# A change to a kernel

A Trainium2 kernel in raw Bass. Each change is traced through the code before it is run; then its result is given, and at the end why.

## The inputs

From the reference program:

~~~python
D_MODEL = 1024
BATCH = 1
SEQ = 256
DEPTH = 2
MEM_LEN = 256
GRID_W = 64
CHUNK = 128
Q_BLOCK = 128
EPS = 1e-6
GM_GROUPS = 4
GM_GROUP_DIM = 128
GM_WIDTH = GM_GROUPS * GM_GROUP_DIM
HEAD_DIM = 64
N_Q_HEADS = 8
N_KV_HEADS = 2
Q_PER_KV = N_Q_HEADS // N_KV_HEADS
ATT_WIDTH = N_Q_HEADS * HEAD_DIM
KV_WIDTH = N_KV_HEADS * HEAD_DIM
ROPE_THETA = 10000.0
MIX_WIDTH = GM_WIDTH + ATT_WIDTH
IN_WIDTH = 2 * GM_WIDTH + ATT_WIDTH + 2 * KV_WIDTH
SPLITS = (GM_WIDTH, 2 * GM_WIDTH, 2 * GM_WIDTH + ATT_WIDTH, 2 * GM_WIDTH + ATT_WIDTH + KV_WIDTH)
X_HEADS = 4
X_HEAD_DIM = D_MODEL // X_HEADS
N_EXPERTS = 16
EC_FACTOR = 2
EXPERT_FF = 1024
RWKV_HEADS = 8
RWKV_HEAD_DIM = 64
RWKV_DIM = RWKV_HEADS * RWKV_HEAD_DIM
DECAY_LORA = 64
ICLR_LORA = 64
GATE_LORA = 128
LNX_EPS = 64e-5
MLA_HEADS = 8
QK_NOPE_DIM = 64
QK_ROPE_DIM = 32
V_HEAD_DIM = 64
Q_LORA_RANK = 256
KV_LORA_RANK = 128
NEG_INF = -1e30
FFN_DIM = 2816
CONV_WIDTH = 3
NORM_EPS = 1e-6
MAX_POS_OFFSET = 1024
def setup_inputs(seed=0):
    out = dict(first_inputs(seed))
    for name, value in second_inputs(seed + 1).items():
        if name != "x":
            out[name + "_2"] = value
    return out
def setup_inputs(seed=0):
    import zlib
    import numpy as np
    out = dict(_drawn_inputs(seed))
    spreads = {}
    factors = {'xattn_norm_g': 4.088,
     'attn_norm_2': 2.767,
     'iclr_base_2': 2.971,
     'lnx_w_2': 6.483,
     'lnx_b_2': 6.608,
     'q_norm_2': 8.0,
     'kv_norm_2': 7.12,
     'conv_b_2': 3.676,
     'final_norm_2': 7.883,
     'ffn_norm_2': 2.969}
    for name, (base, spread) in spreads.items():
        noise = np.random.default_rng([zlib.crc32(name.encode()), seed]).standard_normal(out[name].shape)
        drawn = base * np.exp(spread * noise) if base else spread * noise
        out[name] = jnp.asarray(drawn.astype(out[name].dtype))
    for name, factor in factors.items():
        out[name] = (out[name] * factor).astype(out[name].dtype)
    return out
~~~

## The kernel

This version passes the check below. Parts that the changes do not touch are left out, as marked.

~~~python
import math
import numpy as np
import concourse.bass as bass
from concourse import mybir
from concourse.alu_op_type import AluOpType as ALU
F32 = mybir.dt.float32
F32R = mybir.dt.float32r
I32 = mybir.dt.int32
ACT = mybir.ActivationFunctionType
AX = mybir.AxisListType
P = 128
D = 1024
KD = D // P
T = 256
NT = T // P
L = 2
EPS = 1e-6
BANK = 512
GM_W, GM_G = 512, 4
NQ, NKV, HD = 8, 2, 64
HEADS_QK = NQ + NKV
XH, XD = 4, 256
E, CAP, FF = 16, 32, 1024
RW = 512
PAIRS = RW // P
# ... lines 26 to 30 left out
QL, KVL, PE_D, NOPE = 256, 128, 32, 64
MH = 8
QKD = NOPE + PE_D
LAT = QL + KVL + PE_D
FFN = 2816
NF = FFN // P
# ... lines 37 to 52 left out
W_IN1, W_XK, W_OUT1, W_XQ, W_XV, W_XO = 0, 4, 6, 10, 12, 14
H_IN, H_OUT, H_XQ, H_XV, H_XO, HALVES1 = 0, 7, 11, 15, 19, 23
# ... lines 55 to 68 left out
    at = 0
# ... lines 70 to 81 left out
        at, width = CONST_COLS[name]
# ... lines 83 to 116 left out
def _layout(items):
    cols, at = {}, 0
    for name, width in items:
        cols[name] = (at, width)
# ... lines 121 to 129 left out
for late, cols in ((LATE1, PAR1), (LATE2, PAR2)):
# ... lines 131 to 165 left out
def group(name, pre=(), first=(), mid=(), second=(), post=()):
    GROUPS[name] = (pre, first, mid, second, post)
# ... lines 168 to 174 left out
    group(n, pre=[(n, c)])
# ... lines 176 to 187 left out
      first=[("h1_rstd", 1), ("k_rstd", 1), ("q_rstd", 1), ("v_rstd", 1), ("br_rstd", 1), ("h2_rstd", 1), ("h3_rstd", 1)],
# ... lines 189 to 191 left out
      first=[("h1_mean", 1), ("k_mean", 1), ("q_mean", 1), ("v_mean", 1), ("br_mean", 1), ("h2_mean", 1), ("h3_mean", 2)],
# ... lines 193 to 195 left out
      second=[("l_norm", 4)])
# ... lines 197 to 204 left out
      second=[("n1_T", 4), ("l_T", 2), ("n2_T", 4)])
group("norm_cols_a", first=[("h1_cols_a", KD), ("br_cols_a", KD), ("h2_cols_a", KD), ("h3_cols_a", 4)],
      second=[("n1_cols_a", KD), ("l_cols", 3), ("n2_cols_a", KD)])
group("norm_cols_d", first=[("h1_cols_d", KD), ("br_cols_d", KD), ("h2_cols_d", KD), ("h3_cols_d", 4)],
      second=[("n1_cols_d", KD), ("n1_whole", 1), ("n2_cols_d", KD)])
# ... lines 210 to 221 left out
group("gqa_dve_out", first=[("at_rows", 2)], second=[("o2_cols", 2)])
group("res_pe", first=[("out1_full", 4), ("out2_full", 4)], second=[("out3_full", 4), ("down_full", 4)])
group("x_act", first=[("x_routed_a", 2)])
group("x_dve", first=[("x_routed_d", 2)])
group("res_dve", first=[("x_mixed", 4), ("x_attended", 4)],
      mid=[("x_first", 2)], second=[("h_mixed", 4), ("h_ffn", 4)], post=[("y_final", 2)])
group("mem_pe", first=[("xq_full", 4), ("xv0_full", 2), ("xs_full", 2), ("xv1_full", 2), ("xpT_full", 4), ("xo_full", 4)])
group("mem_act", first=[("xq_cols", 4), ("xv0_rows", 2), ("xs_exp", NT * XH), ("xv1_rows", 2), ("xpT_a", 2), ("xo_cols_a", 4)])
group("memk_pe", first=[("xk_full", 4)])
group("memk_act", first=[("xk_cols", 3)])
group("memk_dve", first=[("xk0_cols", 1)])
group("mem_scale", first=[("xs_scale", 1)])
group("mem_dve", first=[("xs_max", 2), ("xp_rows", 2), ("xpT_d", 2), ("xo_cols_d", 4)])
# ... lines 235 to 241 left out
    group(n, first=[(n, E)])
# ... lines 243 to 246 left out
    group(n, second=[(n, c)])
group("rw_act", second=[("rw_scaled", 14), ("lora_in", 1), ("lora_sig", 8), ("decays", 3)])
group("rw_dve", second=[("mu_set", 1), ("rw_cols", 14), ("log_w", 1), ("log_c", 4), ("c_less", 1)])
for n, c in (("pair_in", 4), ("tok_T", 8), ("tok_a", 8), ("prod_full", 7), ("prod_masked", 9), ("inv_full", 11), ("inv_a", 5),
             ("inv_d", 6), ("u_full", 2), ("u_rows", 2), ("wu_full", 4), ("wu_a", 2), ("wu_d", 2), ("q_full", 2), ("q_set", 2),
             ("g_full", 1), ("g_set", 1), ("h_full", 1), ("h_set", 1), ("state_full", 2 * (NCH - 2)),
             ("state_set", 2 * (NCH - 2)), ("y_full", 2), ("y_cols", 2), ("gates_full", 2 * PAIRS), ("gates_sig", 2 * PAIRS),
# ... lines 254 to 260 stand in the diff
group("mem_hi", first=[("mem_hi", 1)])
group("mem_lo", first=[("mem_lo", 1), ("mem_whole", 1)])
group("parts_hi", first=[("w1_hi", HALVES1)], second=[("w2_hi", HALVES2), ("w_hi", 2 * NUP + NF // 2)])
group("parts_lo", first=[("w1_lo", HALVES1)], second=[("w2_lo", HALVES2), ("w_lo", 2 * NUP + NF // 2)])
group("mla_act", second=[("q2_rows", 4), ("kv2_rows", 8), ("qk2_cols_a", 4), ("merged_cols_a", 4)])
# ... lines 266 to 285 left out
    def at(self, signal, l, k=None):
        sem, base, per, at, n = self.of[signal]
        k = n if k is None else k
        return sem, l * per + (base + at) + k
    def prev(self, signal, l):
        sem, base, per, at, n = self.of[signal]
# ... lines 292 to 296 left out
def allocate(nc, ctx):
# ... lines 298 to 315 left out
    area_at = -(-nc.sbuf_base // 32) * 32
    m.area = sb("area", AREA)
    m.pos_i = sb("pos_i", NT, dt=I32)
    m.ps = ctx.enter_context(nc.psum_tensor("ps", [P, 8, BANK], F32))
# ... lines 320 to 322 left out
    m.at, m.prev = m.s.at, m.s.prev
    def const(name):
        at, width = CONST_COLS[name]
        return m.con[:, at:at + width]
    m.const = const
    m.ident = const("ident")
    def par(cols, name):
        at, width = cols[name]
# ... lines 331 to 345 left out
    m.memT = view(KD, T, at=0)
# ... lines 347 to 356 left out
    m.xqT, m.xv = view(KD, T, at=base), view(NT, D)
    m.xp, m.xpT = view(NT, XH, T), view(NT, XH, T)
# ... lines 359 to 364 left out
    m.mask, m.slots = view(T), view(T)
# ... lines 366 to 387 left out
    m.S = view(NCH - 2, PAIRS, HD, at=9536)
# ... lines 389 to 395 left out
    m.qmT = view(MH, T, at=after_lat + 5 * PAIRS * T)
    m.kmT = m.xn[:, :, :].rearrange("p t (h b) -> p (t h) b", b=T)
# ... lines 398 to 405 left out
    def over(name, base, at, *shape):
        return nc.alloc_sbuf_tensor_at(name, [P, *shape], F32R, offset=base + 4 * at)
    m.act_hi, m.act_lo = over("act_hi", area_at, 0, NF, T), over("act_lo", area_at, NF * T, NF, T)
    m.hi = over("slab_hi", area_at, 12288, 2, SLAB // 2)
    m.hT_hi1 = over("hT_hi1", area_at, 10240, KD, T)
    m.hT_hi = over("hT_hi", area_at, 16384, KD, T)
# ... lines 412 to 418 stand in the diff
    m.fin1 = view(D, at=7168)
    m.fin2 = m.hT[:, 0:4, :].rearrange("p k n -> p (k n)")
# ... lines 421 to 423 left out
def high(m, hi, lo, whole):
    return m.nc.scalar.activation(hi, whole, ACT.Copy)
def low(m, hi, lo, whole):
    return m.nc.vector.tensor_tensor(lo, whole, hi, ALU.subtract)
def act_high_columns(m, act, dst, gain, full, base, done, banks=range(4)):
    for b in banks:
        act.wait_ge(full, base + b + 1)
        for k in (2 * b, 2 * b + 1):
            m.nc.scalar.activation(dst[:, k, :], m.ps[:, b, (k % 2) * T:(k % 2 + 1) * T], ACT.Copy,
                                   scale=gain[:, k:k + 1]).then_inc(done, 1)
# ... lines 434 to 441 left out
        ins = m.nc.tensor.matmul(out, lhs[a], rhs[b], start=start and i == 0, stop=stop and i == 2)
# ... lines 443 to 445 left out
def act_squares(m, act, src, junk, sums, scale, done):
    for s, j, c in zip(src, junk, sums):
        m.nc.scalar.activation(j, s, ACT.Square, scale=scale, accum_out=c).then_inc(done, 1)
def pe_columns(m, src, full, banks=range(4), cols=lambda k: slice(k * P, (k + 1) * P), freed=None):
    for b in banks:
# ... lines 451 to 456 left out
        ins.then_inc(full, 1)
# ... lines 458 to 460 left out
def act_columns(m, act, dst, gain, full, base, done):
    for b in (0, 1):
        act.wait_ge(full, base + b + 1)
        for k in (2 * b, 2 * b + 1):
            m.nc.scalar.activation(dst[:, k, :], m.ps[:, b, (k % 2) * T:(k % 2 + 1) * T], ACT.Copy,
                                   scale=gain[:, k:k + 1]).then_inc(done, 1)
def dve_columns(m, dve, dst, gain, full, base, done):
    for b in (2, 3):
        dve.wait_ge(full, base + b + 1)
# ... lines 470 to 472 left out
def dve_scale_rows(m, dst, src, rstd, done):
    for t in range(NT):
        m.nc.vector.tensor_scalar(dst[:, t, :], src[:, t, :], rstd[:, t:t + 1], None, ALU.mult).then_inc(done, 1)
def pe_rows(m, pe, out, lhs, w, ks, k0, start, stop):
    ins = None
# ... lines 478 to 483 left out
    ins = None
    for i, k in enumerate(ks):
        ins = m.nc.tensor.matmul(out, w[:, k, c:c + P], rhs[:, k, :], start=i == 0, stop=i == len(ks) - 1)
    return ins
def sync_start(m, sp):
    for s in range(SLOTS):
        sp.sem_inc(m.free[s], 1)
    sp.dma_start(m.ident, m.d["consts"][:, 0:P]).then_inc(m.s("ident_loaded"), 16)
# ... lines 492 to 509 left out
    at = CONST_COLS["eps"][0] + eps
# ... lines 511 to 517 left out
    first, second, sums, out = m.stat[:, 0:2], m.stat[:, 2:4], m.stat[:, 66:68], m.stat[:, 64:66]
# ... lines 519 to 543 left out
def sync_first(m, sp, l):
# ... lines 545 to 557 left out
    for kh in range(2):
        ks = slice(4 * kh, 4 * kh + 4)
# ... lines 560 to 578 left out
    def into_slots(first, names, e, held, parts=2):
# ... lines 580 to 588 left out
    sp.wait_ge(*m.at("xo_full", l))
# ... lines 590 to 621 left out
    first, i = ((W_IN1, q // 2) if q < H_OUT else (W_OUT1, q - H_OUT) if q < H_XQ else
                (W_XQ, (q - H_XQ) // 2) if q < H_XV else (W_XV, (q - H_XV) // 2) if q < H_XO else (W_XO, q - H_XO))
# ... lines 624 to 630 left out
    at = IN_HALF[q] * size if first == W_IN1 else buffer * size if first == W_XV else 0
# ... lines 632 to 634 left out
XK_BANKS = (0, 7, 5, 5)
def score_bank(t):
    return 4 * (1 - t)
def tensor_first(m, pe, l):
    nc, ps, at = m.nc, m.ps, m.at
    mm = nc.tensor.matmul
# ... lines 641 to 644 left out
        return m.free[PLAN1[i].slot]
    def parts(q, n):
# ... lines 647 to 653 stand in the diff
                next_columns()
            if j < 2:
# ... lines 656 to 661 stand in the diff
                    if release:
                        free_released(start)
                if kh == 1:
                    ins.then_inc(m.s(full), 1)
            if j == 0:
                ins.then_inc(m.s("half_used"), 1)
            release.append(first + j)
    columns = (m.hT_hi1, m.hT_lo)
# ... lines 670 to 686 stand in the diff
    def next_columns(ready, done, halves, cols=lambda k: slice(k * P, (k + 1) * P)):
        for half in halves:
            pe.wait_ge(*at(ready, l, 2 * half + 2))
            pe_columns(m, m.x, m.s(done), (2 * half, 2 * half + 1), cols)
    if l == 0:
        pe.wait_ge(*at("ident_loaded", 0))
    for half in range(2):
        x_ready(m, pe, l, half)
        pe_columns(m, m.x, m.s("h1_T"), (2 * half, 2 * half + 1))
    def qk_columns(b):
        for i in range(2):
            for t in range(NT):
                if b < 2:
                    h = 2 * (2 * b + i)
                    src = m.rot[:, t, h:h + 2, :].rearrange("p a b -> p (a b)")
                else:
                    src = m.kd[:, t, i].rearrange("p a b -> p (a b)")
# ... lines 704 to 736 left out
    def scores(t):
# ... lines 738 to 766 left out
    memory_keys(0)
# ... lines 768 to 770 left out
    scores(1)
# ... lines 772 to 774 left out
    for t in range(NT):
        for g in range(GM_G):
            ins = mm(ps[:, 5 + t, g * P:(g + 1) * P], w_s[:, g * P:(g + 1) * P], m.vg[:, t, g * P:(g + 1) * P],
                     start=True, stop=True)
# ... lines 779 to 800 stand in the diff
                    start, ins = exact(m, ps[:, 4 + i, c * T:(c + 1) * T], [a[:, k, c * P:(c + 1) * P] for a in w],
                                       [a[:, k, :] for a in columns], k == 0, k == KD - 1)
                    if release:
                        free_released(start)
            ins.then_inc(m.s("xq_full"), 1)
        release.append(W_XQ + j)
    def memory_values(j):
        if j == 0:
            pe.wait_ge(*at("mem_hi", l))
            pe.wait_ge(*at("mem_lo", l))
        for half in range(2):
            w = parts(H_XV + 2 * j + half, BANK)
# ... lines 813 to 818 stand in the diff
                        free_released(start)
                if half == 1:
                    ins.then_inc(m.s(f"xv{j}_full"), 1)
            if half == 0:
                ins.then_inc(m.s("half_used"), 1)
        release.append(W_XV + j)
    memory_values(0)
    pe.wait_ge(*at("xq_cols", l))
    for t in range(NT):
        for h in range(XH):
            for k in range(2):
                ins = mm(ps[:, 4 + 2 * t + h // 2, (h % 2) * T:(h % 2 + 1) * T], m.xqT[:, 2 * h + k, t * P:(t + 1) * P],
                         m.xkT[:, 2 * h + k, :], start=k == 0, stop=k == 1)
# ... lines 832 to 851 stand in the diff
        if c % 2:
            ins.then_inc(m.s("xo_full"), 1)
    into_residual(W_XO, H_XO, "xo_cols_d", 2, "out2_full", lambda: next_columns("x_attended", "h3_T", (0,), expert_cols))
    tensor_experts(m, pe, l, release, free_released, next_columns)
def tensor_experts(m, pe, l, release, free_released, next_columns):
    nc, ps, at, s = m.nc, m.ps, m.at, m.s
    mm = nc.tensor.matmul
    router = m.par1("router")
    def into_sums(nh, t):
        mm(ps[:, 4 + 2 * nh + t, :], m.ident, m.x[:, t, nh * BANK:(nh + 1) * BANK], start=True, stop=False, skip_group_check=True)
    for half in range(2):
# ... lines 863 to 877 left out
        ins = mm(ps[:, 5, t * E:(t + 1) * E], m.router_rows[:, t * P:(t + 1) * P], m.const("expert_sum"), start=True, stop=True)
# ... lines 879 to 882 left out
        ins = nc.tensor.transpose(ps[0:E, 0, t * P:(t + 1) * P], m.aff[:, t, :], m.ident)
# ... lines 884 to 888 left out
        ins = nc.tensor.transpose(ps[:, 1, t * E:(t + 1) * E], m.slots[0:E, t * P:(t + 1) * P], m.ident[0:E, 0:E])
# ... lines 890 to 910 left out
    def expert(e, first=False, second=False, third=False, last=False):
# ... lines 912 to 958 left out
        for half in range(2):
# ... lines 960 to 968 left out
        for nh in range(2):
            pe.wait_ge(m.s("dn_rows_a" if nh == 0 else "dn_rows_d"), n)
            for t in range(NT):
                ins = mm(ps[:, 4 + 2 * nh + t, :], m.pick[:, t * P:(t + 1) * P], m.dn[:, nh, :], start=False, stop=True,
                         skip_group_check=True)
# ... lines 974 to 980 left out
    expert(0, first=True)
    expert(1, second=True)
# ... lines 983 to 993 left out
S_MAX, S_SUM, S_INV = 128, 144, 160
# ... lines 995 to 998 left out
def scalar_first(m, act, l):
    nc, ps, at, s = m.nc, m.ps, m.at, m.s
    go = nc.scalar.activation
    col = lambda c: m.stat[:, c:c + 1]
    def high_columns(dst, src, gain):
        return go(dst, src, ACT.Copy, scale=gain)
    def memory_keys(b):
        act.wait_ge(*at("xk_full", l, b + 1))
        go(m.xkT[:, 2 * b:2 * b + 2, :], two(ps[:, XK_BANKS[b], :]), ACT.Copy).then_inc(s("xk_cols"), 1)
    def split(q, *buffer_used):
        i, *half = half1(m, q)
        landed1(m, act, l, i)
        if buffer_used:
            act.wait_ge(*at(buffer_used[0], l, *buffer_used[1:]))
        high(m, *half).then_inc(s("w1_hi"), 1)
# ... lines 1014 to 1024 left out
    def squares(q0, n, t, b, done):
        act.wait_ge(*at("q_rows" if n == BANK else "k_rows", l, t + 1))
        go(m.qk_sq[:, t, q0:q0 + n], ps[:, b + t, 0:n], ACT.Square, scale=col(64 + t)).then_inc(s(done), 1)
    def gelu(dst, full, b, done):
        for t in range(NT):
            act.wait_ge(*at(full, l, t + 1))
            go(dst[:, t, :], ps[:, b + t, :], ACT.Gelu_apprx_tanh, scale=col(64 + t)).then_inc(s(done), 1)
# ... lines 1032 to 1045 left out
    for b in range(2):
        act.wait_ge(*at("qk_T", l, b + 1))
        go(m.qT[:, 2 * b:2 * b + 2, :], two(ps[:, 4 + b, :]), ACT.Copy).then_inc(s("q_cols"), 1)
# ... lines 1049 to 1052 left out
    for t in range(NT):
# ... lines 1054 to 1056 left out
        for j in range(NQ):
            h = 4 * (j // 2 % 2) + 2 * (j % 2) + j // 4
            go(m.p[:, j, :], two(ps[:, score_bank(t) + j // 2, :])[:, j % 2, :], ACT.Exp, bias=col(S_MAX + NQ * t + j),
               scale=col(96 + NQ * t + h), accum_out=col(S_SUM + NQ * t + h)).then_inc(s("sc_exp"), 1)
# ... lines 1061 to 1084 left out
    act_high_columns(m, act, m.hT_hi1, m.par1("x_g"), *at("h2_T", l, 0), s("h2_cols_a"), (0, 1))
    split(H_XQ, "out1_full")
    act_high_columns(m, act, m.hT_hi1, m.par1("x_g"), *at("h2_T", l, 0), s("h2_cols_a"), (2, 3))
    memory_keys(3)
    split(H_XQ + 1, "out1_full")
    norm_squares(m, act, at("x_mixed", l), s("h2_sq"), m.xp.rearrange("p t h n -> p t (h n)"))
    go(m.mem_hi[:, :, :], m.memT, ACT.Copy).then_inc(s("mem_hi"), 1)
    for b in range(4):
        if b < 2:
            split(H_XQ + 2 + b, "xq_full", b + 1)
        act.wait_ge(*at("xq_full", l, b + 1))
        if b == 2:
# ... lines 1097 to 1104 stand in the diff
    memory_values(0)
    split(H_XV + 3, "xv0_full")
    for t in range(NT):
        act.wait_ge(*at("xs_max", l, t + 1))
        for h in range(XH):
# ... lines 1110 to 1119 stand in the diff
        go(m.hT_hi1[:, 2 * b:2 * b + 2, :], two(ps[:, b, :]), ACT.Copy).then_inc(s("xo_cols_a"), 1)
    split(H_XO + 2, "half_used", 7)
    split(H_XO + 3, "out2_full", 2)
    def expert_order(half):
        part = slice(half * BANK, (half + 1) * BANK)
        act.wait_ge(*at("h3_sq", l, 2 * half + 2))
        for t in range(NT):
            go(m.xn[:, t, part].rearrange("p (c i) -> p i c", c=4), m.x[:, t, part].rearrange("p (i c) -> p i c", c=4), ACT.Copy)\
# ... lines 1128 to 1130 left out
    for half in range(2):
# ... lines 1132 to 1146 left out
    def expert(e):
        n = e + (l * E + 1)
        act.wait_ge(s("gu_full"), n)
        go(m.gu, ps[:, 1, :], ACT.Copy).then_inc(s("gu_rows"), 1)
# ... lines 1151 to 1153 left out
        go(m.dn[:, 0, :], ps[:, 2, :], ACT.Copy).then_inc(s("dn_rows_a"), 1)
# ... lines 1155 to 1161 left out
    for nh in range(2):
        act.wait_ge(*at("acc_full", l, nh + 1))
        go(m.x[:, 0, nh * BANK:(nh + 1) * BANK], ps[:, 4 + 2 * nh, :], ACT.Copy).then_inc(s("x_routed_a"), 1)
# ... lines 1165 to 1171 left out
def gpsimd_first(m, pool, l):
    at, s = m.at, m.s
    if l:
        pool.wait_ge(*at("x_mixed", l - 1))
# ... lines 1176 to 1190 left out
def add_into_x(m, dve, full, base, done, halves=(0, 1)):
    for i in range(2 * halves[0], 2 * halves[-1] + 2):
        nh, t = i // 2, i % 2
        dve.wait_ge(full, base + i + 1)
# ... lines 1195 to 1199 left out
    def split(q):
        dve.wait_ge(*m.at("w1_hi", l, q + 1))
        low(m, *half1(m, q)[1:]).then_inc(m.s("w1_lo"), 1)
    def low_columns(name, gain, halves):
        for half in halves:
# ... lines 1205 to 1216 left out
def vector_mix(m, dve, l):
    v, ps, at, s = m.nc.vector, m.ps, m.at, m.s
    split, low_columns = vector_parts(m, dve, l)
# ... lines 1220 to 1257 left out
    for t in range(NT):
        dve.wait_ge(*at("qkv_full", l, 2 + t + 1))
        scale = m.stat[:, 64 + t:65 + t]
# ... lines 1261 to 1283 left out
        ins = v.tensor_copy(m.kd[:, t], m.rot[:, t, NQ:, :].unsqueeze(2).to_broadcast([P, NKV, 2, HD]))
# ... lines 1285 to 1323 left out
    v.tensor_copy(m.xkT[:, 0:2, :], two(ps[:, XK_BANKS[0], :])).then_inc(s("xk0_cols"), 1)
# ... lines 1325 to 1341 left out
    for half in range(2):
# ... lines 1343 to 1349 left out
def vector_memory(m, dve, l):
    v, ps, at, s = m.nc.vector, m.ps, m.at, m.s
    split, low_columns = vector_parts(m, dve, l)
# ... lines 1353 to 1359 left out
    v.tensor_tensor(m.mem_lo[:, :, :], m.memT, m.mem_hi[:, :, :], ALU.subtract).then_inc(s("mem_lo"), 1)
# ... lines 1361 to 1363 left out
    for t in range(NT):
        dve.wait_ge(*at("xs_full", l, t + 1))
# ... lines 1366 to 1369 left out
    for t in range(NT):
        dve.wait_ge(*at("xs_exp", l, XH * (t + 1)))
        inv = m.stat[:, S_XINV + XH * t:S_XINV + XH * (t + 1)]
        v.reciprocal(inv, m.stat[:, S_XSUM + XH * t:S_XSUM + XH * (t + 1)])
        dve.drain()
        v.tensor_tensor(m.xp[:, t], m.xp[:, t], bc(inv, T), ALU.mult).then_inc(s("xp_rows"), 1)
    for b in range(2):
        dve.wait_ge(*at("xpT_full", l, b + 3))
        v.tensor_copy(m.xpT[:, 1, 2 * b:2 * b + 2, :], two(ps[:, 6 + b, :])).then_inc(s("xpT_d"), 1)
    split(H_XO)
    split(H_XO + 1)
    for b in range(4):
        dve.wait_ge(*at("xo_cols_a", l, b + 1))
        two_k = slice(2 * b, 2 * b + 2)
        v.tensor_tensor(m.hT_lo[:, two_k, :], two(ps[:, b, :]), m.hT_hi1[:, two_k, :], ALU.subtract).then_inc(s("xo_cols_d"), 1)
    if l + 1 < L:
        dve.wait_ge(*at("xv1_full", l))
        v.tensor_tensor(m.memT, m.mem_hi[:, :, :], m.mem_lo[:, :, :], ALU.add).then_inc(s("mem_whole"), 1)
    split(H_XO + 2)
    add_into_x(m, dve, *at("out2_full", l, 0), s("x_attended"), (0,))
    split(H_XO + 3)
    expert_columns(m, dve, l, "h3_cols_d", 1, dve_scaled(m))
    add_into_x(m, dve, *at("out2_full", l, 0), s("x_attended"), (1,))
def dve_scaled(m):
    return lambda dst, src, gain: m.nc.vector.tensor_scalar(dst, src, gain, None, ALU.mult)
def vector_route(m, dve, l):
    v, ps, at, s = m.nc.vector, m.ps, m.at, m.s
# ... lines 1397 to 1424 left out
    v.tensor_tensor(slots, slots, m.mask[0:E], ALU.mult).then_inc(s("top_found"), 1)
# ... lines 1426 to 1432 left out
        ins = v.tensor_scalar(m.onehot[:, t, :], m.const("iota_slot")[:, 0:CAP], m.topc[:, t, bass.ds(e, 1)],
                              m.stat[:, 64 + t:65 + t], ALU.is_equal, ALU.mult)
    ins.then_inc(s("onehot"), 1)
    for t in range(NT):
        ins = v.tensor_scalar(m.gated[:, t, :], m.const("iota_slot"), m.topc[:, t, bass.ds(e, 1)], m.aff[:, t, bass.ds(e, 1)],
                              ALU.is_equal, ALU.mult)
    ins.then_inc(s("gated"), 1)
def vector_experts(m, dve, l):
    v, ps, at, s = m.nc.vector, m.ps, m.at, m.s
# ... lines 1442 to 1470 left out
    for nh in range(2):
        dve.wait_ge(*at("acc_full", l, nh + 1))
        v.tensor_copy(m.x[:, 1, nh * BANK:(nh + 1) * BANK], ps[:, 5 + 2 * nh, :]).then_inc(s("x_routed_d"), 1)
# ... lines 1474 to 1493 left out
def sync_second(m, sp, l):
# ... lines 1495 to 1508 left out
    for part in range(2):
        cols = slice(part * T, (part + 1) * T)
# ... lines 1511 to 1546 left out
def tensor_second(m, pe, l):
    nc, ps, at, s = m.nc, m.ps, m.at, m.s
    mm = nc.tensor.matmul
# ... lines 1550 to 1571 left out
    for half in range(2):
# ... lines 1573 to 1597 left out
    for t in range(NT):
# ... lines 1599 to 1610 left out
        if t == 0:
            pe.wait_ge(*at("kk_sq", l))
            for b in range(2):
                mm(ps[:, 6 + b, :], m.const("head_sum"), m.sq[:, 2 * b:2 * b + 2, :], start=True, stop=True)\
# ... lines 1615 to 1623 left out
            ins = mm(half_bank(m, LORA_BANKS[b], i), up[rows, tile * P:(tile + 1) * P], m.wa[rows, :], start=True, stop=True)
        ins.then_inc(s("lora_full"), 1)
# ... lines 1626 to 1638 stand in the diff
                if k == 0:
                    free_released(ins)
            ins.then_inc(s("br2_full"), 1)
        release.append((W_ORW, W_OMLA)[j])
    for half in range(2):
# ... lines 1644 to 1646 left out
    for j in range(4):
        nh, kh = j // 2, j % 2
# ... lines 1649 to 1686 left out
    for r in range(NF // 2):
# ... lines 1688 to 1691 left out
        for b in order:
            nh, t = b // 2, b % 2
# ... lines 1694 to 1717 left out
        slot, half = PLAN2[W_OUT2 + (q - H_OUT2) // 2].slot, slice(q % 2 * (SLAB // 2), (q % 2 + 1) * (SLAB // 2))
        return m.hi[:, (q + l) % 2], m.ring_lo[:, slot, half], m.ring[:, slot, half]
    slot, half = PLAN2[W_IN2 + q // 2].slot, slice(q % 2 * T, (q % 2 + 1) * T)
# ... lines 1721 to 1724 left out
    half = slice(q % 2 * (SLAB // 2), (q % 2 + 1) * (SLAB // 2))
# ... lines 1726 to 1731 left out
    at = 0
# ... lines 1733 to 1751 left out
    slot, half = PLAN2[W_GATES + j].slot, slice(h * (SLAB // 2), (h + 1) * (SLAB // 2))
# ... lines 1753 to 1755 left out
def tensor_rwkv(m, pe, l, landed, used):
    nc, ps, at, s, M = m.nc, m.ps, m.at, m.s, m.mat
    mm = nc.tensor.matmul
    tiles = [(p, t) for p in range(PAIRS) for t in range(NT)]
    def wait(signal, k=None):
# ... lines 1761 to 1824 left out
    for half in range(2):
# ... lines 1826 to 1832 left out
    for half in range(2):
# ... lines 1834 to 1861 left out
    for half in range(2):
# ... lines 1863 to 1881 left out
    for half in range(2):
# ... lines 1883 to 1947 left out
    for c in range(1, NCH):
        for g in range(2):
# ... lines 1950 to 1960 left out
            for p, r in halves:
                c0 = (p % 2) * T + c * CH
                ins = mm(ps[r, 4 + g, c0:c0 + CH], state(p, r), m.QT[r, p, c * CH:(c + 1) * CH], start=False, stop=True,
                         skip_group_check=True)
# ... lines 1965 to 1967 left out
def tensor_mla(m, pe, l, used, free_released):
    nc, ps, at, s = m.nc, m.ps, m.at, m.s
    mm = nc.tensor.matmul
    head_sum = m.const("head_sum")
    def head_sums(b0, src, signal):
        for b in range(2):
            mm(ps[:, b0 + b, :], head_sum, src[:, 2 * b:2 * b + 2, :], start=True, stop=True).then_inc(s(signal), 1)
    pe.wait_ge(*at("l_norm", l))
    for b, tiles in ((2, (0, 1)), (3, (2,))):
# ... lines 1977 to 2002 left out
    pe.wait_ge(*at("gn_sq", l))
# ... lines 2004 to 2006 left out
    for b in range(8):
# ... lines 2008 to 2011 left out
        elif b >= 6:
            pe.wait_ge(*at(("qk2_cols_a", "qk2_cols_d")[b % 2], l, 1))
        for i in range(2):
            h = 2 * (b % 4) + i
            for t in range(NT):
                src = (m.qm if b < 4 else m.km)[:, t, h, :]
                ins = nc.tensor.transpose(ps[0:QKD, MLA_BANKS[b], i * T + t * P:i * T + (t + 1) * P], src, m.ident)
# ... lines 2019 to 2034 stand in the diff
    up = m.par2("gate_up")
# ... lines 2036 to 2062 left out
MLA_BANKS = (6, 7, 4, 5, 2, 3, 6, 7)
def mla_columns(m, op, b, *args):
    dst = (m.qmT, m.kmT)[b // 4]
# ... lines 2066 to 2068 left out
def mla_scores(m, t):
    if t == 0:
        return m.ps[:, 0:2, :].rearrange("p b (h n) -> p (b h) n", n=P)
    return m.ps[:, 4:8, :].rearrange("p b (h n) -> p (b h) n", n=T)
# ... lines 2073 to 2079 left out
def scalar_second(m, act, l):
    nc, ps, at, s = m.nc, m.ps, m.at, m.s
    go = nc.scalar.activation
# ... lines 2083 to 2094 left out
    def spread(name):
        act.wait_ge(*at(name + "_factors", l))
        go(m.factors[:, :], half_bank(m, 3, 0), ACT.Copy).then_inc(s(name + "_spread"), 1)
# ... lines 2098 to 2113 left out
    for q, banks in SHIFT_ORDER:
        if q < H_OUT2:
            split_in(q)
        for b in banks:
            act.wait_ge(*at("rw_in", l, b + 1))
            for i in (2 * b, 2 * b + 1):
                go(shift_tile(m, i), half_bank(m, SHIFT_BANKS[b], i % 2), ACT.Copy, scale=col(S_MU + i)).then_inc(s("rw_scaled"), 1)
    def lat_rows(t):
        act.wait_ge(*at("lat_full", l, t + 1))
        go(m.lat[:, t, :], ps[:, 3 + t, 0:LAT], ACT.Copy, scale=factor_col(m, l, t)).then_inc(s("lat_rows"), 1)
    lat_rows(0)
    for b in range(2):
        act.wait_ge(*at("kk_full", l, b + 1))
        go(m.rs[:, 2 * b:2 * b + 2, :], two(ps[:, 6 + b, :]), ACT.Sqrt, bias=m.const("kk_eps")).then_inc(s("kk_root"), 1)
# ... lines 2128 to 2137 left out
    go(m.gg, m.gg, ACT.Sigmoid).then_inc(s("gateup_in"), 1)
# ... lines 2139 to 2142 left out
    go(m.C, m.C, ACT.Exp, scale=-1.0).then_inc(s("decays"), 1)
# ... lines 2144 to 2146 left out
    for t in range(NT):
        for i, part in enumerate((slice(0, QL), slice(QL, QL + KVL))):
            n = part.stop - part.start
            go(junk[:, t * (QL + KVL) + part.start:t * (QL + KVL) + part.stop], m.lat[:, t, part], ACT.Square,
               scale=n ** -0.5, accum_out=col(10 + 2 * t + i)).then_inc(s("l_sq"), 1)
    scalar_rwkv(m, act, l)
    for c in range(3):
# ... lines 2154 to 2156 left out
        go(m.latT[:, c, :], half_bank(m, 2 + c // 2, c % 2), ACT.Copy, scale=gain).then_inc(s("l_cols"), 1)
    for i in range(4):
        t, c0, c1 = i // 2, (0, BANK)[i % 2], (BANK, MH * QKD)[i % 2]
        act.wait_ge(*at("q2_full", l, i + 1))
        go(m.qm[:, t].rearrange("p h d -> p (h d)")[:, c0:c1], ps[:, 2 + i % 2, 0:c1 - c0], ACT.Copy).then_inc(s("q2_rows"), 1)
    for b in range(2):
# ... lines 2163 to 2170 stand in the diff
        half = slice(4 * (i % 2), 4 * (i % 2) + 4)
        go(m.km[:, i // 2, half, 0:NOPE], heads[:, :, 0:NOPE], ACT.Copy).then_inc(s("kv2_rows"), 1)
        go(m.vm[:, i // 2, (i % 2) * 256:(i % 2 + 1) * 256].rearrange("p (h d) -> p h d", d=NOPE), heads[:, :, NOPE:], ACT.Copy)\
            .then_inc(s("kv2_rows"), 1)
    for b in range(0, 8, 2):
        act.wait_ge(*at("qk2_T", l, b + 1))
        mla_columns(m, go, b, ACT.Copy).then_inc(s("qk2_cols_a"), 1)
    for b in range(2):
        act.wait_ge(*at("var_full", l, b + 1))
        go(m.C[:, 2 * b:2 * b + 2, :], two(ps[:, b, :]), ACT.Copy).then_inc(s("gn_var"), 1)
    for i, (t, h0, h1) in enumerate(mla_parts()):
        if i == 3:
            act.wait_ge(*at("p2_T", l, 1))
            mla_prob_columns(m, go, 0, 0, ACT.Copy).then_inc(s("p2_cols_a"), 1)
# ... lines 2185 to 2189 left out
    for j in range(2):
        act.wait_ge(*at("p2_T", l, 3 + j))
        mla_prob_columns(m, go, 1, j, ACT.Copy).then_inc(s("p2_cols_a"), 1)
    act.wait_ge(*at("gn_var", l))
    for b in range(2):
        go(m.C[:, 2 * b:2 * b + 2, :], m.C[:, 2 * b:2 * b + 2, :], ACT.Sqrt, bias=m.const("lnx_eps")).then_inc(s("gn_root"), 1)
    split_out(0, "o2_full")
    split_out(1, "o2_full")
    for b in range(4):
        act.wait_ge(*at("merged_T", l, b + 1))
        go(m.hT_hi[:, 2 * b:2 * b + 2, :], two(ps[:, b, :]), ACT.Copy).then_inc(s("merged_cols_a"), 1)
    split_out(2, "out3_half")
    split_out(3, "out3_full", 2)
    def split(q):
        if q < 2 * NUP + NF // 2:
            r = q - 2 * NUP
            landed2(m, act, l, W_UP + q // 2)
            if r >= 2:
                act.wait_ge(*at("dn_half", l, r - 1))
            elif q >= 2:
                act.wait_ge(*at("up_full", l, q - 1))
            else:
                act.wait_ge(*at(*(("n2_T", l, 1), ("out3_full", l))[q]))
            high(m, *ffn_half(m, l, q)).then_inc(s("w_hi"), 1)
# ... lines 2214 to 2217 left out
    for j in range(NUP):
# ... lines 2219 to 2224 left out
        for c in range(2):
            f = 2 * j + c
            go(m.cb[:, j % 2, c, :], half_bank(m, up_bank(j, 0), c), ACT.Identity, bias=m.par2("conv_b")[:, f:f + 1],
               scale=m.par2("conv_w")[:, 2 * NF + f:2 * NF + f + 1]).then_inc(s("up_base"), 1)
# ... lines 2229 to 2248 left out
def mla_prob_columns(m, op, t, j, *args):
    n = (4, 2)[t]
    src = m.ps[:, (2, 4)[t] + j, :].rearrange("p (h k b) -> p h k b", h=n, b=P)
    return op(m.pmT[:, n * j:n * j + n, 0:t + 1, :], src, *args)
def scalar_rwkv(m, act, l):
    ps, at, s, M = m.ps, m.at, m.s, m.mat
    go = m.nc.scalar.activation
    rows = [0]
    def wait(signal, k=None):
# ... lines 2258 to 2266 left out
        for half in range(2):
# ... lines 2268 to 2300 left out
    for half in range(2):
        wait("tok_T", 7 + half)
        src = ps[:, (0, 3)[half], :].rearrange("p (u h n) -> p h u n", h=2, n=HD)
# ... lines 2304 to 2316 left out
    at, s = m.at, m.s
# ... lines 2318 to 2359 left out
def vector_second(m, dve, l):
    v, ps, at, s = m.nc.vector, m.ps, m.at, m.s
# ... lines 2362 to 2382 left out
    for q, banks in SHIFT_ORDER:
# ... lines 2384 to 2388 left out
        for b in banks:
            dve.wait_ge(*at("rw_in", l, b + 1))
            dve.wait_ge(*at("rw_scaled", l, 2 * b + 2))
            for i in (2 * b, 2 * b + 1):
                dst = shift_tile(m, i)
# ... lines 2394 to 2408 left out
        v.tensor_tensor_scan(m.C[:, i, :], m.const("scan"), m.LW[:, i, :], 0.0, ALU.mult, ALU.add).then_inc(s("log_c"), 1)
# ... lines 2410 to 2426 left out
    for i in range(4):
        nh, t = i // 2, i % 2
# ... lines 2429 to 2441 left out
    def split(q):
        if q < 2 * NUP + NF // 2:
            dve.wait_ge(*at("w_hi", l, q + 1))
            low(m, *ffn_half(m, l, q)).then_inc(s("w_lo"), 1)
# ... lines 2446 to 2454 left out
    for j in range(NUP):
# ... lines 2456 to 2464 left out
        for back in (1, 2):
            for c in range(2):
                f = (2 - back) * NF + 2 * j + c
                dst = m.cb[:, j % 2, c, back:]
# ... lines 2469 to 2489 left out
    for i, b in enumerate(DOWN_ORDER[l]):
        nh, t = b // 2, b % 2
# ... lines 2492 to 2504 left out
    bank = two(m.ps[:, b, :])
    return m.nc.vector.tensor_tensor(bank, bank, m.factors[:, :].unsqueeze(1).to_broadcast([P, 2, T]), ALU.mult)
def vector_rwkv(m, dve, l):
    v, ps, at, s, M = m.nc.vector, m.ps, m.at, m.s, m.mat
    tt, stt = v.tensor_tensor, v.scalar_tensor_tensor
    def wait(signal, k=None):
# ... lines 2511 to 2585 left out
        ins = tt(chunk(m.G, c), inner(c), m.const("eye64").unsqueeze(1).to_broadcast(tall), ALU.add)
# ... lines 2587 to 2769 left out
~~~

## The check

Each version is built for the chip and then run in the instruction-level simulator with its race detector on. The run must end, and the outputs must be finite and agree with the reference within bounds. A version can fail by a data race, a semaphore race, a deadlock, NaN or inf, wrong values, a read of memory that it has not written, or a refusal by the build. The simulator fills memory that was never written with NaN and refuses most reads of bytes that still belong to an earlier tile. The race detector takes semaphore waits and drains, with what follows from them, as order. Queue order serves between TensorE's matmuls and transposes, except in the row-tile case below; on another engine it does not order a compute instruction's write after an earlier compute instruction's read, whatever the distance. It also counts as data races, when nothing orders them, two engines on one PSUM bank and 32-partition quadrant, reads included; two matmuls from different row tiles of one tiling mode into one bank and quadrant; and two Pool instructions in which different Q7 cores both read or both write the same 16 partitions, the cores being counted from each operand's start partition. A wait on an engine's compute instruction covers its earlier compute instructions. Most reads of SBUF or PSUM bytes last written under another tensor's name are refused, padding included.

## Change 1, to the kernel above

~~~diff
--- before.py
+++ after.py
@@ -254,7 +254,7 @@
              ("gate_hi", 5), ("gate_lo", 5), ("gates_half", 1)):
     group(n, second=[(n, c)])
 group("gn_pe", second=[("gn_full", 2), ("bonus_full", 2), ("var_full", 2), ("gateup_full", 2)])
-group("gn_act", second=[("gateup_in", 1), ("gn_sq", 2), ("mask_set", 2), ("gn_var", 2), ("gn_root", 2)])
+group("gn_act", second=[("gateup_in", 1), ("gn_sq", 2), ("mask_set", 3), ("gn_var", 2), ("gn_root", 2)])
 group("gn_dve", second=[("y_mid", 2), ("bonus_in", 1), ("bonus_read", 1), ("ya_cols", 2)])
 group("mla_pe", second=[("q2_full", 4), ("kv2_full", 4), ("qk2_T", 8), ("br2_full", 8), ("merged_T", 4), ("out3_half", 1), ("up_full", 2 * NUP), ("dn_half", NF // 2 - 1)])
 group("half_pe", first=[("half_used", 7)])
@@ -412,7 +412,7 @@
     m.n1_hi = over("n1_hi", area_at, after_lat + 5 * PAIRS * T, KD, T)
     m.n1_lo = over("n1_lo", area_at, 16384, KD, T)
     m.gate_hi = over("gate_hi", area_at, 16704, SLAB // 2)
-    m.ident_r, m.causal_r = over("ident_r", area_at, 0, P), over("causal_r", area_at, P, P)
+    m.ident_r, m.causal_r = over("ident_r", area_at, 0, P), over("causal_r", area_at, P, 2, P)
     m.hT_lo = over("hT_lo", hT_at, 0, KD, T)
     m.mem_hi, m.mem_lo = over("mem_hi", xn_at, 0, KD, T), over("mem_lo", area_at, 0, KD, T)
     m.ring_lo = over("ring_lo", ring_at, 0, SLOTS, SLAB)
@@ -647,7 +647,7 @@
         pe.wait_ge(*at("w1_lo", l, q + 1))
         hi, lo = half1(m, q)[1:3]
         return [a if len(a.shape) == 3 else a.rearrange("p (k n) -> p k n", n=n) for a in (hi, lo)]
-    def into_residual(first, q0, cols, half_cols, full, next_columns):
+    def into_residual(first, q0, cols, half_cols, full, next_columns, second_bank_read=None):
         for j in range(4):
             nh, kh = j // 2, j % 2
             if j == 3:
@@ -656,6 +656,8 @@
                 pe.wait_ge(*at(cols, l, half_cols * (j + 1)))
             w = parts(q0 + j, BANK)
             for t in range(NT):
+                if j == 0 and t == 1 and second_bank_read:
+                    pe.wait_ge(*second_bank_read)
                 for k in range(4):
                     start, ins = exact(m, ps[:, 4 + 2 * nh + t, :], [a[:, 4 * kh + k, t * P:(t + 1) * P] for a in columns],
                                        [a[:, k, :] for a in w], kh == 0 and k == 0, kh == 1 and k == 3)
@@ -670,17 +672,17 @@
     release = []
     def free_released(ins):
         ins.then_inc(used(release.pop()), 1)
-    def tile_columns(out, w, c, rhs):
-        for k in range(KD):
+    def tile_columns(out, w, c, rhs, ks):
+        for k in ks:
             ins = mm(out, w[:, k, c * P:(c + 1) * P], rhs[:, k, :], start=k == 0, stop=k == KD - 1)
             if k == 0 and release:
                 free_released(ins)
         return ins
-    def memory_keys(b, tiles=(0, 1)):
+    def memory_keys(b, tiles=(0, 1), ks=range(KD)):
         w = weights(W_XK + b // 2)
         for i in tiles:
-            ins = tile_columns(ps[:, XK_BANKS[b], i * T:(i + 1) * T], w, 2 * (b % 2) + i, m.memT)
-        if i == 1:
+            ins = tile_columns(ps[:, XK_BANKS[b], i * T:(i + 1) * T], w, 2 * (b % 2) + i, m.memT, ks)
+        if i == 1 and ks[-1] == KD - 1:
             ins.then_inc(m.s("xk_full"), 1)
             if b % 2:
                 release.append(W_XK + b // 2)
@@ -779,22 +781,23 @@
         ins.then_inc(m.s("mix_full"), 1)
     memory_keys(1, (0,))
     probability_columns(1)
+    memory_keys(1, (1,), range(0, 3))
     attended(1)
-    memory_keys(1, (1,))
+    memory_keys(1, (1,), range(3, KD))
     pe.wait_ge(*at("gm_rows", l))
     memory_keys(2, (0,))
     pe.wait_ge(*at("br_xn", l))
     pe_columns(m, m.xn, m.s("br_T"))
     memory_keys(2, (1,))
-    pe.wait_ge(*at("xk_cols", l, 2))
-    into_residual(W_OUT1, H_OUT, "br_cols_d", 4, "out1_full", lambda: next_columns("x_mixed", "h2_T", (0,)))
+    into_residual(W_OUT1, H_OUT, "br_cols_d", 4, "out1_full", lambda: next_columns("x_mixed", "h2_T", (0,)), at("xk_cols", l, 2))
     memory_keys(3, (0,))
     next_columns("x_mixed", "h2_T", (1,))
     memory_keys(3, (1,))
     pe.wait_ge(*at("h2_cols_d", l))
-    pe.wait_ge(*at("xk_cols", l))
     for j in range(2):
         for i in (2 * j, 2 * j + 1):
+            if i == 1:
+                pe.wait_ge(*at("xk_cols", l))
             w = parts(H_XQ + i, T)
             for c in range(2):
                 for k in range(KD):
@@ -813,6 +816,8 @@
             for t in range(NT):
                 for k in range(4):
                     kk = 4 * half + k
+                    if j == 1 and half == 1 and t == 1 and k == 2:
+                        turned_probabilities()
                     start, ins = exact(m, ps[:, 2 * j + t, :], [a[:, kk, t * P:(t + 1) * P] for a in (m.mem_hi, m.mem_lo)],
                                        [a[:, k, :] for a in w], kk == 0, kk == KD - 1)
                     if release:
@@ -832,20 +837,23 @@
                 if release:
                     free_released(ins)
         ins.then_inc(m.s("xs_full"), 1)
+    def turned_probabilities():
+        pe.wait_ge(*at("xp_rows", l))
+        for b in range(4):
+            mt = b // 2
+            for i in range(2):
+                for t in range(NT):
+                    ins = nc.tensor.transpose(ps[:, 4 + b, i * T + t * P:i * T + (t + 1) * P],
+                                              m.xp[:, t, 2 * (b % 2) + i, mt * P:(mt + 1) * P], m.ident)
+            ins.then_inc(m.s("xpT_full"), 1)
     memory_values(1)
-    pe.wait_ge(*at("xp_rows", l))
-    for b in range(4):
-        mt = b // 2
-        for i in range(2):
-            for t in range(NT):
-                ins = nc.tensor.transpose(ps[:, 4 + b, i * T + t * P:i * T + (t + 1) * P],
-                                          m.xp[:, t, 2 * (b % 2) + i, mt * P:(mt + 1) * P], m.ident)
-        ins.then_inc(m.s("xpT_full"), 1)
     pe.wait_ge(*at("xpT_a", l))
     pe.wait_ge(*at("xpT_d", l))
-    pe.wait_ge(*at("xv1_rows", l))
+    pe.wait_ge(*at("xv0_rows", l))
     for c in range(KD):
         h = c // 2
+        if c == KD // 2:
+            pe.wait_ge(*at("xv1_rows", l))
         for mt in range(2):
             ins = mm(ps[:, c // 2, (c % 2) * T:(c % 2 + 1) * T], m.xv[:, mt, c * P:(c + 1) * P], m.xpT[:, mt, h, :],
                      start=mt == 0, stop=mt == 1)
@@ -1097,8 +1105,8 @@
             split(H_XV, "xq_full", 3)
         go(m.xqT[:, 2 * b:2 * b + 2, :], two(ps[:, 4 + b, :]), ACT.Copy).then_inc(s("xq_cols"), 1)
     split(H_XV + 1, "xq_full")
-    def memory_values(j):
-        for t in range(NT):
+    def memory_values(j, tiles=range(NT)):
+        for t in tiles:
             act.wait_ge(*at(f"xv{j}_full", l, t + 1))
             go(m.xv[:, t, j * BANK:(j + 1) * BANK], ps[:, 2 * j + t, :], ACT.Copy).then_inc(s(f"xv{j}_rows"), 1)
     split(H_XV + 2, "half_used", 5)
@@ -1110,10 +1118,11 @@
             go(m.xp[:, t, h, :], two(ps[:, 4 + 2 * t + h // 2, :])[:, h % 2, :], ACT.Exp, bias=col(S_XMAX + XH * t + h),
                scale=col(S_XSCALE + t), accum_out=col(S_XSUM + XH * t + h)).then_inc(s("xs_exp"), 1)
     split(H_XO, "half_used", 6)
-    memory_values(1)
+    memory_values(1, (0,))
     for b in range(2):
         act.wait_ge(*at("xpT_full", l, b + 1))
         go(m.xpT[:, 0, 2 * b:2 * b + 2, :], two(ps[:, 4 + b, :]), ACT.Copy).then_inc(s("xpT_a"), 1)
+    memory_values(1, (1,))
     split(H_XO + 1, "xv1_full")
     for b in range(4):
         act.wait_ge(*at("xo_full", l, b + 1))
@@ -1626,13 +1635,15 @@
     tensor_rwkv(m, pe, l, landed, used)
     release.extend((W_GATES + PAIRS - 1, W_GATES, W_GATES + 1))
     tensor_mla(m, pe, l, used, free_released)
-    pe.wait_ge(*at("o2_cols", l))
+    pe.wait_ge(*at("o2_cols", l, 1))
     for j, src in ((1, m.o2T), (0, m.yaT)):
         if j == 0:
             pe.wait_ge(*at("ya_cols", l))
         w = weights((W_ORW, W_OMLA)[j], 4, D)
-        for i in range(4):
+        for i in ((0, 2, 1, 3), range(4))[1 - j]:
             nh, t = i // 2, i % 2
+            if j == 1 and i % 2 == 1 and nh == 0:
+                pe.wait_ge(*at("o2_cols", l))
             for k in range(4):
                 ins = mm(ps[:, 4 * j + i, :], src[:, k, t * P:(t + 1) * P], w[:, k, nh * BANK:(nh + 1) * BANK],
                          start=k == 0, stop=k == 3)
@@ -2019,16 +2030,22 @@
                 if b == 0 and i == 0 and t == 0:
                     ins.then_inc(used(W_LAT), 1)
         ins.then_inc(s("qk2_T"), 1)
+    pe.wait_ge(*at("qk2_cols_a", l, 2))
+    mm(ps[:, MLA_BANKS[2], :], head_sum, m.const("scan").unsqueeze(1).to_broadcast([P, 2, T]), start=True, stop=True)
     pe.wait_ge(*at("qk2_cols_a", l))
     pe.wait_ge(*at("qk2_cols_d", l))
     pe.wait_ge(*at("mask_set", l))
     pe.wait_ge(*at("gn_var", l))
     for t in range(NT):
         n = (t + 1) * P
+        mask, in_bank = m.causal_r[:, 1 - t:, :], BANK // n
         for h in range(MH):
-            out = mla_scores(m, t)[:, h, :]
-            mm(out, m.qmT[0:QKD, h, t * P:(t + 1) * P], m.kmT[0:QKD, h, 0:n], start=True, stop=False, skip_group_check=True)
-            ins = mm(out[:, t * P:], m.ident_r[:, :], m.causal_r[:, :], start=False, stop=True, skip_group_check=True)
+            scores = mla_scores(m, t)
+            if h % in_bank == 0:
+                mm(scores[:, h:h + in_bank, :].rearrange("p h (k n) -> p h k n", n=P), m.ident_r[:, :],
+                   mask.unsqueeze(1).to_broadcast([P, in_bank, t + 1, P]), start=True, stop=False, skip_group_check=True)
+            ins = mm(scores[:, h, :], m.qmT[0:QKD, h, t * P:(t + 1) * P], m.kmT[0:QKD, h, 0:n], start=False, stop=True,
+                     skip_group_check=True)
             if h in (MH // 2 - 1, MH - 1):
                 ins.then_inc(s("s2_full"), 1)
     pe.wait_ge(*at("gateup_in", l))
@@ -2163,8 +2180,9 @@
         act.wait_ge(*at("y_mid", l, b + 1))
         go(m.LW[:, 2 * b:2 * b + 2, :], m.y[:, 2 * b:2 * b + 2, :], ACT.Square, scale=HD ** -0.5).then_inc(s("gn_sq"), 1)
     act.wait_ge(*at("bonus_in", l))
-    for dst, src in ((m.ident_r, m.ident), (m.causal_r, m.const("causal"))):
-        go(dst[:, :], src, ACT.Copy).then_inc(s("mask_set"), 1)
+    for dst, src, scale in ((m.ident_r[:, :], m.ident, 1.0), (m.causal_r[:, 0, :], m.ident, 0.0),
+                            (m.causal_r[:, 1, :], m.const("causal"), 1.0)):
+        go(dst, src, ACT.Copy, scale=scale).then_inc(s("mask_set"), 1)
     for i in range(4):
         act.wait_ge(*at("kv2_full", l, i + 1))
         heads = ps[:, 2 + i % 2, :].rearrange("p (h d) -> p h d", d=2 * NOPE)
~~~

### Trace

**Step 1. Hunks in order.**
- gn_act: `("mask_set", 2)` becomes 3.
- `causal_r` grows to `2, P`, area columns P to 3P.
- `into_residual` gains `second_bank_read`, waited at j = 0, t = 1. W_OUT1 passes `at("xk_cols", l, 2)`, which stood before the call.
- `tile_columns` and `memory_keys` take `ks`; tile 1 of `memory_keys(1)` (bank 7) is cut at k = 3 around `attended(1)`.
- The full `xk_cols` wait moves to i == 1 of the xq loop (bank 5).
- The xpT transposes (banks 4 to 7) move into `memory_values(1)`, at half 1, t = 1, k = 2.
- The xo loop waits `xv0_rows` first and `xv1_rows` at c = 4.
- ScalarE reads xv1 tile 0, then does xpT_a, then xv1 tile 1.
- o2: wait of 1 first, order (0, 2, 1, 3), full wait at i = 1.
- MLA: an extra matmul into bank 4; mask first, then scores; three `mask_set` writes.

**Step 2. mask_set and the MLA scores.**
ScalarE's loop makes three writes and three increments, matching the new count 3. For t = 0, n = 128 and in_bank = 4; the mask is `causal_r[:, 1:, :]`, broadcast to [P, 4, 1, 128], which is 512 columns. For t = 1, in_bank = 2 and the mask is both planes, [P, 2, 2, 128], again 512. The first is one bank of `ps[:, 0:2]`, the second one bank of `ps[:, 4:8]`. The mask matmul with `start=True` clears and then sets the bits of the whole bank; each head's `start=False` matmul adds. Plane 0 is ident times 0.0, which is zero. At h = 3 and h = 7 the increments remain. The sums are the earlier ones with the addends swapped. Whether columns 2P to 3P of the area are free at that time depends on views in left-out lines.

**Step 3. The extra matmul.**
It writes `MLA_BANKS[2]` = bank 4. ScalarE copies the even b, so `qk2_cols_a` 2 covers b = 0 and b = 2, the reader of bank 4. The later t = 1 mask matmul overwrites it on the same engine with `start=True`. `scan` is T wide (it runs beside `m.LW[:, i, :]`), so [P, 2, T] fills 512 columns. Nothing reads the result.

**Step 4. memory_keys(1) cut in two.**
Does the accumulation in bank 7 survive `attended(1)`? The k = 0 matmul has `start=True` and k = 3 continues with `start=False`. Tile 0 of the same bank already waited there, unread, across `attended(1)` before the change, and a 512-wide attended output would fill a bank. The banks of `attended` are left out. The `xk_full` increment comes only when `ks[-1] == KD - 1`, so its count is unchanged.

**Step 5. The xk_cols waits.**
XK_BANKS is (0, 7, 5, 5); ScalarE's `xk_cols` counts b = 1, 2, 3. `into_residual` at j = 0, t = 0 writes bank 4, then waits for 2 before bank 5. Bank 4's earlier readers lie before `br_xn`, on which the branch columns depend. In the xq loop i = 0 writes bank 4, whose out1 contents VectorE read for `x_mixed`, ahead of `h2_cols_d`. Then i = 1 waits for all three before bank 5. Both hold.

**Step 6. Semaphore counts of the moved transposes.**
Do xv1 and xpT have separate semaphores? `at` returns `sem, l * per + (base + at) + k`: a signal has an offset inside its group, and the group's signals count on one semaphore. The group is `("xq_full", 4), ("xv0_full", 2), ("xs_full", 2), ("xv1_full", 2), ("xpT_full", 4), ("xo_full", 4)`, and the diff leaves it alone. Offsets within layer 0's mem_pe part: xv1_full waits for 9 and 10, xpT_full for 11 to 14, xo_full from 15.

The increments TensorE now makes, by hand:
- 4 xq, 2 xv0, 2 xs: value 8.
- xv1, half 1, t = 0, bank 2 complete: 9.
- t = 1: k = 0 and k = 1 into bank 3, then `turned_probabilities()`: b = 0 to 3 give 10, 11, 12, 13.
- k = 2 and k = 3 into bank 3, six matmuls through `exact`; then `xv1_full`: 14.

**Step 7. The waits against those values.**
ScalarE: `memory_values(1, (0,))` waits 9, correct. xpT_a b = 0 waits 11, which is after transposes b = 0 and 1: late but safe. b = 1 waits 12, safe. Then `memory_values(1, (1,))` waits `xv1_full` 2, which is 10. That was already met by transpose b = 0. ScalarE then does `go(m.xv[:, t, ...], ps[:, 2 * j + t, :], ACT.Copy)` with j = 1, t = 1: a read of bank 3.

Does anything else hold this read until TensorE's 14? The strongest wait ScalarE has made is 12, at transpose b = 2. The six matmuls into bank 3 come after transpose b = 3 on TensorE's queue. Nothing orders them before ScalarE's read. It is a read of a partial sum, and two engines on one bank with all four quadrants. The Trainium skill states that TensorE writing and ScalarE reading one bank and quadrant at once is a collision that the hardware does not arbitrate.

**Step 8. Second consequence.**
`split(H_XO + 1, "xv1_full")` also waits for 10. It writes a high half whose earlier user appears to be H_XV + 3; TensorE still reads that weight half for k = 2 and 3. The buffer index is left out, so this second race is likely, not shown.

**Step 9. The rest of the group.**
VectorE's xpT_d waits 13 and 14 come no earlier than their transposes. On mem_act, ScalarE now counts xv1_rows 15, xpT_a 16 and 17, xv1_rows 18. TensorE's full `xpT_a` wait is 18, so it covers everything, including xv1 tile 1; the 16 for `xv1_rows` at c = 4 is then redundant. No cycle forms: the xp_rows wait needs only xs_exp and earlier work, and `half_used` 6 is incremented in half 0. All increments of mem_pe come from one engine in program order, so this is not different increments racing for one wait; the wait simply names the wrong instruction.

**Step 10. o2.**
`((0, 2, 1, 3), range(4))[1 - j]` gives (0, 2, 1, 3) for j = 1; t = 0 tiles go first, and i = 1 waits for both `o2_cols`. Who last read bank 6 is in left-out lines, as are the br2 consumers' waits. All this comes after the first-layer fault.

**Step 11. Weighing.**
The bank 3 fault is in layer 0's first half, and rests on printed counts. The missing order exists on every schedule, so the detector should report it before any wrong xv value reaches the output. A data race between TensorE's last xv1 matmuls and ScalarE's copy of bank 3 is forecast.

Verdict before the run: it fails with a data race (chance of passing: 4 in 100).

### Result

The version failed with a data race.

~~~text
PsumBankConflict: PSUM bank conflict (core 0): Activation READ(ps) and the earlier PE WRITE(ps) both use PSUM bank 3, partitions 0-31, and nothing orders them: the earlier instruction is PE instruction #833 and engine Activation is only synchronized with PE instructions through #826.
Prior Instruction I-4966 :  PE Matmult out=[dt.float32@ps_set+1536:[[4096, 128], [1, 512]]] in=[dt.float32r@slab_hi_51_set+3072:[[4096, 128], [1, 512]], dt.float32r@mem_lo_61_set+1664:[[2048, 128], [1, 128]]] start_tensor_calc=False stop_tensor_calc=False tile_size=(128, 128) tile_position=(0, 0) 
Current Instruction I-826 : ACT Activation wait:S[mem_pe]>=10 out=[dt.float32@area_set+5632:[[18752, 128], [1, 512]]] in=[dt.float32@ps_set+1536:[[4096, 128], [1, 512]], 0, 1, 0] func=ActivationFunctionType.Copy  update:S[mem_act]++1
~~~

## Trying a fix

Step 7 found this fault: Activation I-826 copies bank 3 after `mem_pe` >= 10, which transpose b = 0 supplies, while the prior PE Matmult I-4966 still fills it. `xpT_full` can leave `xv1_full`'s count: `memk_pe`, finished earlier in each layer, can carry it. `xpT_a` repeats the slip and moves to `memk_act`.

~~~diff
--- before.py
+++ after.py
@@ -226,8 +226,8 @@
 group("res_dve", first=[("x_mixed", 4), ("x_attended", 4)],
       mid=[("x_first", 2)], second=[("h_mixed", 4), ("h_ffn", 4)], post=[("y_final", 2)])
-group("mem_pe", first=[("xq_full", 4), ("xv0_full", 2), ("xs_full", 2), ("xv1_full", 2), ("xpT_full", 4), ("xo_full", 4)])
-group("mem_act", first=[("xq_cols", 4), ("xv0_rows", 2), ("xs_exp", NT * XH), ("xv1_rows", 2), ("xpT_a", 2), ("xo_cols_a", 4)])
-group("memk_pe", first=[("xk_full", 4)])
-group("memk_act", first=[("xk_cols", 3)])
+group("mem_pe", first=[("xq_full", 4), ("xv0_full", 2), ("xs_full", 2), ("xv1_full", 2), ("xo_full", 4)])
+group("mem_act", first=[("xq_cols", 4), ("xv0_rows", 2), ("xs_exp", NT * XH), ("xv1_rows", 2), ("xo_cols_a", 4)])
+group("memk_pe", first=[("xk_full", 4), ("xpT_full", 4)])
+group("memk_act", first=[("xk_cols", 3), ("xpT_a", 2)])
 group("memk_dve", first=[("xk0_cols", 1)])
 group("mem_scale", first=[("xs_scale", 1)])
~~~

On `mem_pe` the second `xv1_full` is now 10 at the last matmul into bank 3, and `xpT_full` runs 5 to 8 on `memk_pe`. No semaphore is added, and each keeps one incrementing engine. The `xpT_a` wait no longer covers xv1 tile 1, but c = 4 waits for 16 before banks 2 and 3. The main risk is a hidden second fault: the wider `causal_r`, or the o2 order with its left-out readers. Chance of passing: 72 in 100.

The patched version passed the check.

The run confirms that no race is left on bank 3 and that the moved `xpT_full` and `xpT_a` counts hold; the patched version was not run on a chip. The patch cures the fault: the copy's wait of 10 now comes from the last matmul into bank 3. It gives up no part of the change. The `memk_act` hunk was not tested alone. A group of its own for `xpT_full` would also serve, at one more semaphore.

## Why change 1 failed

The deciding rule is the code's cumulative count. Signals of one group share a semaphore, because `at` returns `sem, l * per + (base + at) + k`, so a wait names its producer only while increments are issued in the order that the group lists.

Before the change the transposes followed `memory_values(1)`, as `xpT_full` follows `xv1_full` in the group, and ScalarE's copy was ordered after the whole of tile 1.

On a chip, the PSUM page has TensorE writing and ScalarE reading one bank and quadrant raise a collision with wrong data; without overlap, a partial sum could still be copied (not run).

The trace in hindsight. Steps 6 and 7 decided it, and both hold.

Step 8's second race, through `split(H_XO + 1, "xv1_full")`, stays likely and was not run alone, since the buffer index is left out. In the patched version that wait stands for the end of xv1, so it is closed as well. Step 9's redundant wait at c = 4 is needed there, because `xpT_a` no longer covers xv1 tile 1.

Step 2's free columns, step 4's attended banks, step 5's earlier bank 4 readers and step 10's bank 6 reader rest on left-out lines. The patch does not touch them, and the check passed with them as the change left them.

To carry over. When instructions move past each other on an engine whose signals share one cumulative semaphore, recount each signal's value in the new issue order and check that no wait can be met before its producer has finished; a wait that is met later than that is still safe if no cycle of waits forms.
